# A change to a kernel

A Trainium2 kernel in raw Bass. Each change is traced through the code before it is run; then its result is given, and at the end why.

## The inputs

From the reference program:

~~~python
D_MODEL = 1024
BATCH = 1
SEQ = 128
DEPTH = 2
DEC_BATCH = 1
DEC_SEQ = 256
PAST_LEN = 128
GRID_W = 64
N_EVEN = (DEPTH + 1) // 2
N_ODD = DEPTH // 2
CHUNK = 128
Q_BLOCK = 128
RET_HEADS = 4
RET_DK = 128
RET_DV = 128
ML_HEADS = 4
ML_DK = 128
ML_DV = 128
GQA_HEADS = 8
GQA_KV_HEADS = 2
GQA_HD = 64
DIFF_HEADS = 4
DIFF_DH = 64
ROPE_THETA = 10000.0
PEER_HEADS = 8
N_KEYS = 128
N_EXPERTS = N_KEYS * N_KEYS
PK_DIM = 256
PK_TOPK = 16
PEER_BLOCK = 128
N_MOD = 6
ALPHA = (2 * DEPTH) ** 0.25
BETA = (8 * DEPTH) ** -0.25
LN_EPS = 1e-5
RMS_EPS = 1e-6
EVEN_WIDTHS = (RET_HEADS * RET_DK, RET_HEADS * RET_DK, RET_HEADS * RET_DV, RET_HEADS * RET_DV,
               ML_HEADS * ML_DK, ML_HEADS * ML_DK, ML_HEADS * ML_DV, ML_HEADS * ML_DV, 4 * ML_HEADS)
EVEN_IN = sum(EVEN_WIDTHS)
EVEN_MIX = RET_HEADS * RET_DV + ML_HEADS * ML_DV
ODD_IN = sum(ODD_WIDTHS)
ODD_MIX = GQA_HEADS * GQA_HD + DIFF_HEADS * 2 * DIFF_DH
~~~

The reference program's inputs, by name, type and shape:

~~~text
x_prompt: float32 [1, 128, 1024]
x_sample: float32 [1, 256, 1024]
state_ret: float32 [1, 1, 2, 4, 128, 128]
state_mlstm_C: float32 [1, 1, 2, 4, 128, 128]
state_mlstm_n: float32 [1, 1, 2, 4, 128]
state_mlstm_m: float32 [1, 1, 2, 4]
cache_gqa_k: float32 [1, 1, 128, 2, 64]
cache_gqa_v: float32 [1, 1, 128, 2, 64]
cache_diff_k: float32 [1, 1, 128, 4, 2, 64]
cache_diff_v: float32 [1, 1, 128, 4, 128]
c: float32 [1, 1024]
c_ctx: float32 [1024]
ada_w: float32 [2, 1024, 6144]
ada_b: float32 [2, 6144]
ln_g: float32 [2, 2, 1024]
ln_b: float32 [2, 2, 1024]
even_w_in: float32 [1, 1024, 4112]
even_b_gate: float32 [1, 16]
ret_decay_logit: float32 [1, 2, 4]
ret_gn_g: float32 [1, 512]
ml_gn_g: float32 [1, 512]
even_w_out: float32 [1, 1024, 1024]
odd_w_in: float32 [1, 1024, 2304]
q_norm_g: float32 [1, 64]
k_norm_g: float32 [1, 64]
diff_lambda: float32 [1, 4, 64]
diff_subln_g: float32 [1, 128]
odd_w_out: float32 [1, 1024, 1024]
peer_w_q: float32 [2, 1024, 2048]
peer_sub_keys: float32 [2, 2, 128, 128]
peer_u: float32 [2, 16384, 1024]
peer_v: float32 [2, 16384, 1024]
~~~

## The kernel

This version passes the check below. Parts that the changes do not touch are left out, as marked.

~~~python
from contextlib import ExitStack
import math
import numpy as np
import concourse.bass as bass
from concourse import mybir
from concourse.alu_op_type import AluOpType as ALU
F32 = mybir.dt.float32
F32R = mybir.dt.float32r
BF16 = mybir.dt.bfloat16
F16 = mybir.dt.float16
U32 = mybir.dt.uint32
ACT = mybir.ActivationFunctionType
AX = mybir.AxisListType.X
P = 128
# ... lines 15 to 17 left out
T = TT * P
# ... lines 19 to 21 left out
HW = H * P
GQ_HEADS, KV_HEADS, HD = 8, 2, 64
# ... lines 24 to 27 left out
CH = 512
# ... lines 29 to 46 left out
class Steps:
    def __init__(self, eng, sem):
        self.eng, self.sem, self.n = eng, sem, 0
    def mark(self, ins):
        self.n += 1
        ins.then_inc(self.sem, 1)
    def wait(self):
        self.eng.wait_ge(self.sem, self.n)
    def seq(self, ins):
        self.mark(ins)
        self.wait()
def build(nc, I, O):
# ... lines 59 to 76 left out
    with top:
# ... lines 78 to 105 left out
        def mod_add(dve, v, l, PM, a, b):
# ... lines 107 to 109 left out
            for part in (1, 4):
                if a <= part < b:
                    m = MOD[:, l, part * KB:(part + 1) * KB, :]
                    v.seq(dve.tensor_scalar_add(m, m, 1.0))
        def modulation():
            with ExitStack() as st:
                SLOTS = 4
                W = sb(st, "ada_w_ring", [P, SLOTS, KB, HALF_COLS])
                E = sb(st, "cond_e", [P, KB, 2])
# ... lines 119 to 189 left out
        def transpose_modulate(HT, l, first, split=None, ahead=(), COLS=None, gate=True):
            with ExitStack() as st:
                PT = ps(st, "xt_ps", [P, 4, CH])
# ... lines 193 to 199 left out
                def mod(part, kb, cond):
                    return MOD[:, l, part * KB + kb, cond:cond + 1]
# ... lines 202 to 254 left out
        def even_project(HT, HH, HL, W, w_in, QKT, RV, RG, MVA, MO, LI, FF, RT):
            DT, QD, KD, CD = RT
            with ExitStack() as st:
# ... lines 258 to 312 left out
                def _(pe):
                    for n in range(NCH):
# ... lines 315 to 317 left out
                        for i in range(items(n + 1) - items(n)):
# ... lines 319 to 321 left out
                            for k in range(KB):
                                for part, (w, h) in enumerate(((hi, HH), (hi, HL), (lo, HH))):
                                    at = dict(start=(k == 0 and part == 0), stop=(k == KB - 1 and part == 2))
# ... lines 325 to 357 left out
                def _(act):
# ... lines 359 to 415 left out
                    a.mark(act.activation(LI[:, :], PG[0:64, 0:T], ACT.Identity, bias=GB[0:64, :]))
                    a.mark(act.activation(FF[:, :], PG[64:P, 0:T], ACT.Identity, bias=GB[64:P, :]))
                    a.wait()
                @block.vector
                def _(dve):
# ... lines 421 to 431 left out
                    v.mark(dve.tensor_scalar_mul(LG[:, 2, :], LG[:, 1, :], -1.0))
# ... lines 433 to 435 left out
                    for n in range(2 * H):
                        keep = CST[:, C_KEEPF:C_KEEPF + P] if n < H else CST[:, C_KEEPB:C_KEEPB + P]
                        v.mark(dve.tensor_tensor(EX[:, n, :], EX[:, n, :], keep, ALU.mult))
# ... lines 439 to 457 left out
        def retention(QKT, RV, MIX, RT):
            DT, QD, KD, CD = RT
            with ExitStack() as st:
                S0 = sb(st, "state0", [P, 2, H, P])
                SU = sb(st, "state1", [P, 2, H, P])
                NS = sb(st, "prompt_state", [P, 2, H, P])
                AT = sb(st, "att_t", [P, 2, TT, P])
                QF = sb(st, "q_decayed", [P, 2, 2, 2, P])
                KR = sb(st, "k_decayed", [P, 2, 4, P])
                PA = ps(st, "att_ps", [P, 2, CH])
                PK = ps(st, "k_rows_ps", [P, 2, CH])
                PS = ps(st, "state_ps", [P, 2, CH])
# ... lines 470 to 518 left out
                def _(act):
                    def rows(h):
# ... lines 521 to 523 left out
                        for n, (t, d) in enumerate(KINDS):
                            ins = act.activation(KR[:, h % 2, n, :], PK[:, h % 2, t * P:(t + 1) * P], ACT.Copy,
                                                 scale=KD[:, d * H + h:d * H + h + 1])
                        ins.then_inc(k_rows, 1)
# ... lines 528 to 537 left out
                def _(dve):
                    def begin(h):
# ... lines 540 to 544 left out
                        for d in range(2):
                            ins = dve.tensor_tensor(QF[:, h % 2, d, :, :], QKT[:, h, P:T].rearrange("p (t l) -> p t l", t=2),
                                                    QD[:, d * H + h:d * H + h + 1, :].broadcast_to([P, 2, P]), ALU.mult)
                        ins.then_inc(q_dec, 1)
# ... lines 549 to 551 left out
                    for h in range(H):
                        dve.wait_ge(st_done, h + 1)
                        dve.tensor_copy(NS[:, :, h, :], PS[:, h % 2, 0:2 * P].rearrange("p (d e) -> p d e", d=2))
                        for d in range(2):
                            ins = dve.scalar_tensor_tensor(SU[:, d, h, :], S0[:, d, h, :], CD[:, d * H + h:d * H + h + 1],
                                                           PS[:, h % 2, (2 + d) * P:(3 + d) * P], ALU.mult, ALU.add)
                        ins.then_inc(st_taken, 1)
# ... lines 559 to 561 left out
        def fold_norm(dve, v, l, first, n):
            sc, sh = (MOD[:, l, (first + i) * KB:(first + i + 1) * KB, :] for i in (1, 0))
            g, b = (LNC[:, i, n, :].unsqueeze(2).broadcast_to([P, KB, 2]) for i in range(2))
            v.mark(dve.tensor_tensor(FOLD[:, 0, :, :], sc, g, ALU.mult))
            v.seq(dve.tensor_tensor(FOLD[:, 1, :, :], sc, b, ALU.mult))
            v.seq(dve.tensor_tensor(FOLD[:, 1, :, :], FOLD[:, 1, :, :], sh, ALU.add))
        def norm_tile(dve, v, f, t, S, root_in, root_out, scaled):
# ... lines 569 to 571 left out
            for i in range(2):
                v.mark(dve.bn_stats(S[1][:, i, :], x[:, i * CH:(i + 1) * CH]))
# ... lines 574 to 592 left out
        def fold_tile(act, PT, HT, t, turned, taken):
            c = COND[t]
            act.wait_ge(turned, t + 1)
            for kb in range(KB):
                ins = act.activation(HT[:, t, kb, :], PT[:, kb // 4, kb % 4 * P:(kb % 4 + 1) * P], ACT.Identity,
                                     scale=FOLD[:, 0, kb, c:c + 1], bias=FOLD[:, 1, kb, c:c + 1])
            ins.then_inc(taken, 1)
# ... lines 600 to 613 left out
        def out_project(MIX, MT, W, w_in, l, HH, HL, ahead, behind, RG=None):
            with ExitStack() as st:
                S = norm_tiles(st)
                HT = sb(st, "next_ht", [P, TT, KB, P])
# ... lines 618 to 622 left out
                PT = ps(st, "mix_t_ps", [P, 2, CH])
# ... lines 624 to 675 left out
                def _(dve):
                    v = Steps(dve, v_step)
                    fold_norm(dve, v, l, 3, 2 * l)
                    for t in range(TT if RG is not None else 0):
                        a, b = t * 2 * H, (t + 1) * 2 * H
                        for h in range(2 * H):
                            v.mark(dve.bn_stats(HS[:, a + h, :], MIX[:, t, h, :]))
                        v.wait()
                        for h in range(2 * H):
                            v.mark(dve.bn_aggr(HM[:, a + h, :], HS[:, a + h, :]))
# ... lines 686 to 689 left out
                        for h in range(2 * H):
                            m = MIX[:, t, h, :]
                            v.mark(dve.tensor_scalar(m, m, HM[:, a + h, 0:1], HR[:, a + h:a + h + 1], ALU.subtract, ALU.mult))
# ... lines 693 to 700 left out
                    for t in range(TT):
                        split_tile(dve, v, HT, HH, HL, t, x_taken)
        class Map:
            def __init__(self, base, size):
                self.base, self.size = base, size
            def at(self, name, offset, shape, dt=F32):
                n = math.prod(shape[1:]) * (2 if dt in (BF16, F16) else 4)
                assert offset % 32 == 0 and offset + n <= self.size, (name, offset, n, self.size)
                return nc.alloc_sbuf_tensor_at(unique(name), shape, dt, offset=self.base + offset)[(slice(None),) * len(shape)]
        EARLY = 64
        SEL_N = 2 * PH
        TAIL_N, GATE_N, LAST_N = (9, 3, 3, 4), T // 16, 5
        assert SEL_N + sum(TAIL_N) + GATE_N + LAST_N == EARLY
        def hidden_products(pe, PH_, UH, UL, HH, HL, n, uh, ul, g_done, h_done):
            pe.wait_ge(uh, n + 1)
            pe.wait_ge(ul, n + 1)
            if n >= 2:
                pe.wait_ge(g_done, n - 1)
            b = n % 2
            for k in range(KB):
                for part, (u, x) in enumerate(((UH, HH), (UH, HL), (UL, HH))):
                    mm = pe.matmul(PH_[:, b, 0:T], u[:, b, k * P:(k + 1) * P], x[:, k, :],
                                   start=(k == 0 and part == 0), stop=(k == KB - 1 and part == 2))
            mm.then_inc(h_done, 1)
        def peer_front(l, M, shared, ada):
            (HH, HL, U, UH, UL, HG, V0, W0, PH_, HD, u_in, uh, ul, h_done, g_done, v0_in, w0_in, WQ, KEY, wq_in, key_in) = shared
            with ExitStack() as st:
                WQH, WQL = (M.at(n, M.phase + o, [P, 2, KB, P], F32R) for n, o in (("wq_hi", 0), ("wq_lo", 8192)))
                o = M.phase + 16384
                take = {}
                for name, shape, dt in (("q_t", [P, 2, T], F32), ("scores", [P, 2, TT, N_KEYS], F32), ("scores_rest", [P, TT, N_KEYS], F32),
                                        ("key_top", [P, TT, SEL_N, TOPK], F32), ("key_at", [P, TT, SEL_N, TOPK], U32),
                                        ("key_at_b", [P, TT, SEL_N, TOPK], BF16), ("cand", [P, TT, 112], F32), ("cand_rest", [P, TT, 112], F32),
                                        ("top_v", [P, TT, PH, TOPK], F32), ("top_at", [P, TT, PH, TOPK], U32),
                                        ("is_digit", [P, PH * TOPK, TOPK], BF16), ("picked", [P, TT, 3, PH * TOPK], F32),
                                        ("gate_sum", [P, TT * PH], F32), ("iota_16", [P, TOPK], BF16), ("mod_rows", [P, 2, 256], F32),
                                        ("mod_pick", [P, 32], F32)):
                    if name.startswith("mod") and ada is None:
                        continue
                    n = -(-math.prod(shape[1:]) * (2 if dt in (BF16, F16) else 4) // 32) * 32
                    if o < M.wq and o + n > M.wq:
                        o = M.wq + 16384 + 1024
                    if name == "is_digit":
                        LN = M.at("ln_rows", o, [P, 2, D])
                    take[name] = M.at(name, o, shape, dt)
                    o += n
                (QT, S, SR, V, IX, IB, CA, CB, TV, TP, EQ, GS, SUM, IO) = (take[n] for n in (
                    "q_t", "scores", "scores_rest", "key_top", "key_at", "key_at_b", "cand", "cand_rest", "top_v", "top_at",
                    "is_digit", "picked", "gate_sum", "iota_16"))
                NT_ = TT * PH * TOPK
                DI = M.at("digits", M.wq, [P, 4, NT_], U32)
# ... lines 752 to 760 stand in the diff
                GD, GR = M.at("gate_twice", M.v0, [P, T, 2]), M.at("gate_rest", M.v0 + 3072, [P, P, 2])
                IOB = M.at("iota_b", M.phase + 69632, [P, P], F16)
                COLS = M.at("gate_cols", M.v0 + 4096, [P, KB, 2, P])
                (qh, ql, q_done, q_taken, s_done, s_taken, s_used, v_step, e_in, e_out, picked, turned, pk_taken, lr_ready,
                 w_done, w_taken) = (sem(st, n) for n in (
                    "wq_hi_ready", "wq_lo_ready", "q_done", "q_taken", "s_done", "s_taken", "s_used", "v_step", "e_in", "e_out",
                    "picked", "turned", "pick_taken", "one_hots_ready", "w_done", "w_taken"))
                v_gate, ln_in, x_step, x_back, cols_made, gate_rows, gate_taken = (sem(st, n) for n in (
                    "gate_split", "ln_rows_in", "x_step", "x_restored", "gate_cols_made", "gate_rows", "gate_taken"))
                hg_out = [sem(st, f"hidden_stored{n}") for n in range(2)]
                w_out = [sem(st, f"w_stored{n}") for n in range(2)]
                early = ExitStack()
                PQ = ps(early, "q_ps", [P, 2, CH])
                PS = ps(early, "score_ps", [P, CH])
                if ada is not None:
                    PIECES, HALVES, SLOTS = 4 * ADA_CH, 2 * ADA_CH, 4
                    AW = M.at("ada_w_ring", M.v0, [P, SLOTS, 4, 256])
                    ROW, PICK = take["mod_rows"], take["mod_pick"]
                    PR = ps(early, "mod_row_ps", [P, 2, CH])
                    PM = ps(early, "mod_ps", [P, N_MOD * KB * 2])
                    aw_in = [sem(st, f"ada_w_in{n}") for n in range(SLOTS)]
                    aw_used, row_done, row_ready, mod_turned, rows_zero, pick_made, mod_made = (sem(st, n) for n in (
                        "ada_w_used", "row_done", "row_ready", "mod_turned", "rows_zero", "pick_made", "mod_made"))
                early.close()
                PT = ps(st, "pick_ps", [P, CH])
                PW = ps(st, "spread_ps", [P, 4, CH])
                block = st.enter_context(nc.Block())
                def halves_by(b):
                    return min(3 * b + 3, 4 * ADA_CH) // 2
                def ada_piece(m):
                    half, kg = divmod(m, 2)
                    n, hf = divmod(half, 2)
                    return I["ada_w"][ada * ADA_CH + n][:, 4 * kg:4 * kg + 4, 256 * hf:256 * hf + 256]
                @block.sync
                def _(sp):
                    def wq_load(r):
                        sp.wait_ge(ql, 2 * (r - 2) + 2)
                        sp.dma_start(WQ[:, r % 2], I["peer_w_q"][l, r // 2][:, :, r % 2 * 256:r % 2 * 256 + 256]).then_inc(wq_in[r % 2], 16)
                    def u_load(c):
                        sp.wait_ge(ul, JC * (c - 1))
                        sp.dma_start(U[c % 2].rearrange("p j n -> p (j n)"), I["peer_u"][l, c].rearrange("p j k i -> p (j k i)")).then_inc(u_in[c % 2], 16)
                    def spill(m):
                        sp.wait_ge(g_done, 4 * m + 4)
                        sp.dma_start(HD[:, m], HG[:, m % 2]).then_inc(hg_out[m % 2], 16)
                    def store(g):
                        sp.wait_ge(w_taken, 8 * g + 8)
                        sp.dma_start(WD[:, g].rearrange("p j t -> p (j t)"), WS[:, g % 2].rearrange("p j t -> p (j t)")).then_inc(w_out[g % 2], 16)
                    if ada is not None:
                        for m in range(SLOTS):
                            sp.dma_start(AW[:, m], ada_piece(m)).then_inc(aw_in[m], 16)
                    sp.dma_start(LN[:, 0, :], spread(I["ln_g"][l, 0:1, :], D)).then_inc(ln_in, 16)
# ... lines 812 to 833 left out
                    sp.wait_ge(w_done, T // 4)
# ... lines 835 to 845 left out
                @block.tensor
                def _(pe):
                    def query(b):
                        pe.wait_ge(qh, b + 1)
                        pe.wait_ge(ql, b + 1)
                        if b >= 2:
                            pe.wait_ge(q_taken, b - 1)
                        for k in range(KB):
                            for part, (w, x) in enumerate(((WQH, HH), (WQH, HL), (WQL, HH))):
                                mm = pe.matmul(PQ[:, b % 2, 0:T], w[:, b % 2, k, :], x[:, k, :],
                                               start=(k == 0 and part == 0), stop=(k == KB - 1 and part == 2))
                        mm.then_inc(q_done, 1)
                    def scores(b):
                        pe.wait_ge(q_taken, b + 1)
                        if b == 0:
                            pe.wait_ge(key_in, 16)
                        else:
                            pe.wait_ge(s_taken, b)
                        for t in range(TT):
                            mm = pe.matmul(PS[:, t * P:(t + 1) * P], QT[:, b % 2, t * P:(t + 1) * P], KEY[:, b % 2, :], start=True, stop=True)
                        mm.then_inc(s_done, 1)
                    def mod_piece(m):
                        half, kg = divmod(m, 2)
                        pe.wait_ge(aw_in[m % SLOTS], 16 * (m // SLOTS + 1))
                        if kg == 0 and half >= 2:
                            pe.wait_ge(row_ready, half - 1)
                        for i in range(4):
                            mm = pe.matmul(PR[32 * i:32 * i + 2, half % 2, 0:256], CT[:, 4 * kg + i, :], AW[:, m % SLOTS, i, :],
                                           start=(kg == 0), stop=(kg == 1))
                        mm.then_inc(aw_used, 1)
                    def mod_turn(half):
                        pe.wait_ge(row_ready, half + 1)
                        for c in range(2):
                            at = (half * 2 + c) * 2
                            mm = pe.matmul(PM[:, at:at + 2], ROW[:, half % 2, c * P:(c + 1) * P], PICK[:, 0:2], start=True, stop=True)
                        mm.then_inc(mod_turned, 1)
                    def hidden(n):
                        hidden_products(pe, PH_, UH, UL, HH, HL, n, uh, ul, g_done, h_done)
                    def picks(t):
                        pe.wait_ge(picked, t + 1)
                        if t:
                            pe.wait_ge(pk_taken, t)
                        for kind in range(3):
                            mm = pe.transpose(PT[:, kind * P:(kind + 1) * P], GS[:, t, kind, :], ident)
                        mm.then_inc(turned, 1)
                    def gates(h):
                        pe.wait_ge(lr_ready, h + 1)
                        for q in range(4 * h, 4 * h + 4):
                            if q >= 4:
                                pe.wait_ge(w_taken, q - 3)
# ... lines 896 to 902 stand in the diff
                        c, half = divmod(r, 2)
                        if r == 0:
                            pe.wait_ge(cols_made, 1)
                            pe.wait_ge(pk_taken, TT)
                        else:
                            pe.wait_ge(gate_taken, r)
                        for kb in range(4):
                            mm = pe.matmul(PT[:, kb * P:(kb + 1) * P], COLS[:, 4 * half + kb, c, :], ident, start=True, stop=True)
                        mm.then_inc(gate_rows, 1)
                    if ada is not None:
                        pe.wait_ge(rows_zero, 2)
                        pe.wait_ge(pick_made, 1)
                    for b in range(SEL_N):
                        query(b)
                        if ada is not None:
                            mod_piece(3 * b)
                        if b:
                            scores(b - 1)
                        if ada is not None:
                            mod_piece(3 * b + 1)
                            for half in range(halves_by(b - 2) if b >= 2 else 0, halves_by(b - 1) if b else 0):
                                mod_turn(half)
                        hidden(b)
                        if ada is not None:
                            mod_piece(3 * b + 2)
                    scores(SEL_N - 1)
                    if ada is not None:
                        for half in range(halves_by(SEL_N - 2), HALVES):
                            mod_turn(half)
                    n = SEL_N
                    for t, few in enumerate(TAIL_N):
                        for _ in range(few):
                            hidden(n)
                            n += 1
                        if t < TT:
                            if t == 0:
                                pe.wait_ge(s_taken, SEL_N)
                            if t == 0 and ada is not None:
                                pe.wait_ge(mod_made, 1)
                            picks(t)
                    for h in range(GATE_N):
                        gates(h)
                        if h < 4:
                            gate_row(h)
                        hidden(n)
                        n += 1
                    for _ in range(LAST_N):
                        hidden(n)
                        n += 1
                @block.scalar
                def _(act):
# ... lines 954 to 984 left out
                    def pick_rows(t):
# ... lines 986 to 989 left out
                        act.activation(I1[:, at, :], PT[:, P:2 * P].unsqueeze(2).broadcast_to(twice), ACT.Copy)
                        act.activation(I2[:, at, :], PT[:, 2 * P:3 * P].unsqueeze(2).broadcast_to(twice), ACT.Copy).then_inc(pk_taken, 1)
                    def spread_rows(q):
                        act.wait_ge(w_done, q + 1)
# ... lines 994 to 996 left out
                        act.activation(WS[:, g % 2, :, 4 * k:4 * k + 4], PW[:, q % 4, :].rearrange("p (t j) -> p j t", t=4),
# ... lines 998 to 1023 left out
                    for h in range(GATE_N):
# ... lines 1025 to 1036 left out
                def _(dve):
# ... lines 1038 to 1046 left out
                    def top16(many):
                        for x, rest, top, at in many:
                            v.mark(dve.max(top[:, 0:8], x))
                        v.wait()
                        for x, rest, top, at in many:
                            v.mark(dve.max_index(at[:, 0:8], top[:, 0:8], x))
                        for x, rest, top, at in many:
                            v.mark(dve.match_replace(rest, top[:, 0:8], x, NEG))
                        v.wait()
                        for x, rest, top, at in many:
                            v.mark(dve.max(top[:, 8:16], rest))
                        v.wait()
                        for x, rest, top, at in many:
                            v.mark(dve.max_index(at[:, 8:16], top[:, 8:16], rest))
# ... lines 1061 to 1065 left out
                    def select_pairs(h):
                        v1, v2 = V[:, :, 2 * h, :], V[:, :, 2 * h + 1, :]
                        v.mark(dve.tensor_tensor(CA[:, :, 0:64].rearrange("p t (a b) -> p t a b", a=4),
# ... lines 1069 to 1072 left out
                                                v2[:, :, 0:4].unsqueeze(2).broadcast_to([P, TT, 12, 4]), ALU.add))
                        top16([(CA[:, t, :], CB[:, t, :], TV[:, t, h, :], TP[:, t, h, :]) for t in range(TT)])
                    def digits():
                        tp = TP[:, :, :, :].rearrange("p t h k -> p (t h k)")
                        v.mark(dve.tensor_single_scalar(DI[:, 0, :], tp, 4, ALU.logical_shift_right))
                        v.mark(dve.tensor_single_scalar(DI[:, 1, :], tp, 15, ALU.bitwise_and))
                        v.mark(dve.tensor_single_scalar(DI[:, 2, :], tp, 2, ALU.logical_shift_right))
                        v.mark(dve.tensor_single_scalar(DI[:, 3, :], tp, 3, ALU.bitwise_and))
                        v.mark(dve.tensor_scalar(HI[:, :], tp, 64.0, None, ALU.is_ge))
                        v.wait()
                    def digit_pairs():
                        v.mark(dve.scalar_tensor_tensor(DF[:, 0, :], DI[:, 2, :], -12.0, DI[:, 0, :], ALU.add, ALU.subtract))
                        v.mark(dve.tensor_tensor(DF[:, 1, :], DI[:, 3, :], DI[:, 1, :], ALU.subtract))
                        v.wait()
                        v.seq(dve.tensor_tensor(DF[:, :, :], DF[:, :, :], HI[:, :].unsqueeze(1).broadcast_to([P, 2, NT_]), ALU.mult))
                        twice = [P, 2, NT_, 2]
                        v.seq(dve.tensor_tensor(AB[:, :, :, :], DF[:, :, :].unsqueeze(3).broadcast_to(twice),
                                                DI[:, 0:2, :].unsqueeze(3).broadcast_to(twice), ALU.add))
                    def key_numbers(t, c):
                        if t == 0 and c == 0:
                            dve.wait_ge(x_back, TT)
                        v.seq(dve.tensor_tensor(EQ[:, :, :].rearrange("p n (a b) -> p n a b", b=2),
                                                AB[:, c, t * P:(t + 1) * P, :].unsqueeze(2).broadcast_to([P, P, TOPK // 2, 2]),
                                                IO[:, :].rearrange("p (a b) -> p a b", b=2).unsqueeze(1).broadcast_to([P, P, TOPK // 2, 2]),
                                                ALU.is_equal))
                        eq = EQ[:, :, :].rearrange("p (h k) a -> p h k a", h=PH)
                        v.seq(dve.tensor_tensor(eq, eq, IB[:, t, c:SEL_N:2, :].unsqueeze(2).broadcast_to([P, PH, TOPK, TOPK]), ALU.mult))
                    def key_sums(t, c):
                        ins = dve.tensor_reduce(GS[:, t, 1 + c, :], EQ[:, :, :], AX, ALU.add)
                        if c == 0:
                            v.seq(ins)
                        else:
                            ins.then_inc(picked, 1)
                            dve.wait_ge(picked, t + 1)
                    def softmax_in():
                        v.seq(dve.tensor_copy(SUM[:, :], TV[:, :, :, 0].rearrange("p t h -> p (t h)")))
                        tv = TV[:, :, :, :].rearrange("p t h k -> p (t h) k")
                        dve.tensor_tensor(tv, tv, SUM[:, :].unsqueeze(2).broadcast_to([P, TT * PH, TOPK]), ALU.subtract).then_inc(e_in, 1)
                    def softmax_out():
                        dve.wait_ge(x_back, TT)
                        dve.wait_ge(e_out, 1)
                        tv = TV[:, :, :, :].rearrange("p t h k -> p (t h) k")
                        v.seq(dve.tensor_reduce(SUM[:, :], tv, AX, ALU.add))
                        v.seq(dve.reciprocal(SUM[:, :], SUM[:, :]))
                        v.seq(dve.tensor_tensor(GS[:, :, 0, :].rearrange("p t (h k) -> p t h k", h=PH), TV[:, :, :, :],
                                                SUM[:, :].rearrange("p (t h) -> p t h", t=TT).unsqueeze(3).broadcast_to([P, TT, PH, TOPK]), ALU.mult))
                    def split_gate(t):
                        dve.wait_ge(pk_taken, t + 1)
                        at = slice(t * P, (t + 1) * P)
                        v.seq(dve.tensor_copy(G1[:, at, :], GD[:, at, :]))
                        v.seq(dve.tensor_tensor(GR[:, :, :], GD[:, at, :], G1[:, at, :], ALU.subtract))
# ... lines 1124 to 1141 stand in the diff
                        for n in range(2):
                            dve.memset(PR[:, n, :], 0.0).then_inc(rows_zero, 1)
                        dve.tensor_reduce(PICK[:, :], ident.rearrange("p (j c) -> p c j", j=4), AX, ALU.add).then_inc(pick_made, 1)
                    query_low(0)
                    query_low(1)
                    low_part(0)
                    v.mark(dve.tensor_copy(IO[:, :], iota[:, 0:TOPK]))
                    for b in range(SEL_N):
                        low_part(b + 1)
                        if b + 2 < SEL_N:
                            query_low(b + 2)
                        if b:
                            select_keys(b - 1)
                            if b % 2 == 0:
                                select_pairs(b // 2 - 1)
                    n = SEL_N + 1
                    low_part(n)
                    select_keys(SEL_N - 1)
                    low_part(n + 1)
                    select_pairs(PH - 1)
                    low_part(n + 2)
                    softmax_in()
                    digits()
                    low_part(n + 3)
                    v.seq(dve.tensor_copy(IB[:, :, :, :], IX[:, :, :, :]))
                    digit_pairs()
                    low_part(n + 4)
                    if ada is not None:
                        dve.wait_ge(mod_turned, HALVES)
                        mod_add(dve, v, ada, PM, 0, N_MOD)
                        dve.sem_inc(mod_made, 1)
                    softmax_out()
                    v.mark(dve.tensor_copy(IOB[:, :], iota))
                    n += 5
                    for t in range(TT):
                        for c in range(2):
                            key_numbers(t, c)
                            low_part(n)
                            n += 1
                            key_sums(t, c)
                            if c == 0:
                                low_part(n)
                                n += 1
                    low_part(n)
                    low_part(n + 1)
                    split_gate(0)
                    low_part(n + 2)
                    split_gate(1)
                    low_part(n + 3)
                    split_gate(2)
                    low_part(n + 4)
# ... lines 1193 to 1204 stand in the diff
        def peer_experts(l, M, shared, out, behind, next_h):
            (HH, HL, U, UH, UL, HG, V0, W0, PH_, HD, u_in, uh, ul, h_done, g_done, v0_in, w0_in, WQ, KEY, wq_in, key_in) = shared
            with ExitStack() as st:
                V1 = M.at("v_slot1", M.phase + 6144, [P, JC, D])
                W1 = M.at("w_ring1", M.phase + 22528, [P, T // TG, JC * TG])
                VH, VL = (M.at(n, M.phase + o, [P, 2, D], F32R) for n, o in (("v_hi", 28672), ("v_lo", 36864)))
                G, A = (M.at(n, M.phase + o, [P, 2, T]) for n, o in (("gelu", 45056), ("act", 48128)))
                AH, AL = (M.at(n, M.phase + o, [P, 2, T], F32R) for n, o in (("act_hi", 51200), ("act_lo", 54272)))
                LN = M.at("ln_rows", M.phase + 57344, [P, 2, D])
                S = (M.at("ln_tmp", M.phase + 65536, [P, D]), M.at("ln_stats", M.phase + 69632, [P, 2, 6]),
                     M.at("ln_moments", M.phase + 69696, [P, TT, 4]))
                LATE = N_KEYS - JC
                VHX, VLX = (M.at(n, o, [P, JC, D], F32R) for n, o in (("v_hi_late", M.u), ("v_lo_late", M.u + 16384)))
                AHX, ALX = (M.at(n, o, [P, JC, T], F32R) for n, o in (("act_hi_late", 0), ("act_lo_late", M.u + 32768)))
                HT = M.at("next_ht", M.phase + 6144, [P, TT, KB, P])
                NHH, NHL = next_h if out is None else (None, None)
                V, W = (V0, V1), (W0, W1)
                PO = ps(st, "out_ps", [P, TT, 2, CH])
                v_in, w_in = (v0_in, sem(st, "v_in1")), (w0_in, sem(st, "w_in1"))
                hg_in = [sem(st, f"hidden_in{n}") for n in range(2)]
                x_ready = sem(st, "x_ready")
                (row_in, v_step, vh, vl, a_made, a_done, o_done, root_in, root_out, x_out, f_done, scaled, normed, x_turned, x_taken) = (
                    sem(st, n) for n in ("row_in", "v_step", "vh_ready", "vl_ready", "a_made", "a_done", "o_done", "root_in", "root_out",
                                         "x_out", "f_done", "scaled", "normed", "x_turned", "x_taken"))
                block = st.enter_context(nc.Block())
                CHUNKS = N_KEYS // JC
                ORDER = [*range(EARLY // JC, CHUNKS), *range(EARLY // JC)]
                AT = {c: m for m, c in enumerate(ORDER)}
                BLOCKS = [JC * c + j for c in ORDER for j in range(JC)]
                PLACE = {n: o for o, n in enumerate(BLOCKS)}
                @block.sync
                def _(sp):
                    def load_v(m):
                        if m >= 2:
                            sp.wait_ge(vl, JC * (m - 1))
                        sp.dma_start(V[m % 2].rearrange("p j n -> p (j n)"), I["peer_v"][l, ORDER[m]].rearrange("p j d -> p (j d)")).then_inc(v_in[m % 2], 16)
                    def load_w(m):
                        if m >= 2:
                            sp.wait_ge(a_made, JC * (m - 1))
                        j = JC * ORDER[m]
                        sp.dma_start(W[m % 2], WD[:, :, j:j + JC, :].rearrange("p g j t -> p g (j t)")).then_inc(w_in[m % 2], 16)
                    def load_u(c):
                        sp.wait_ge(ul, JC * (c - 1))
                        sp.dma_start(U[c % 2].rearrange("p j n -> p (j n)"), I["peer_u"][l, c].rearrange("p j k i -> p (j k i)")).then_inc(u_in[c % 2], 16)
                    def load_hidden(c):
                        if c >= 2:
                            sp.wait_ge(a_made, JC * AT[c - 2] + JC)
                        sp.dma_start(HG[:, c % 2], HD[:, c]).then_inc(hg_in[c % 2], 16)
                    load_v(1)
                    load_w(1)
                    load_hidden(0)
# ... lines 1256 to 1274 left out
                def _(pe):
                    def hidden(n):
                        hidden_products(pe, PH_, UH, UL, HH, HL, n, uh, ul, g_done, h_done)
                    def outs(o, t):
                        ah, al, vh_, vl_ = (x[:, o % 2] for x in (AH, AL, VH, VL)) if o < LATE else (x[:, o - LATE] for x in (AHX, ALX, VHX, VLX))
                        for c in range(2):
                            for part, (a, x) in enumerate(((ah, vh_), (ah, vl_), (al, vh_))):
                                mm = pe.matmul(PO[:, t, c, :], a[:, t * P:(t + 1) * P], x[:, c * CH:(c + 1) * CH],
                                               start=(o == 0 and part == 0), stop=(o == N_KEYS - 1 and part == 2), skip_group_check=True)
# ... lines 1284 to 1385 left out
        def peer_buffers(l):
            M = Map(ROOM, nc.sbuf_usable_end - ROOM)
            M.u, M.picks, M.v0, M.phase = 36864, 86016, 93696, 110080
            M.wq = M.phase + 32768
# ... lines 1390 to 1403 left out
        def peer(l, buffers, out=None, behind=(), next_h=None):
            with ExitStack() as st:
# ... lines 1406 to 1409 left out
                V0 = M.at("v_slot0", M.v0, [P, JC, D])
                W0 = M.at("w_ring0", M.phase, [P, T // TG, JC * TG])
                HD = nc.dram_tensor(unique("hidden_early"), [P, EARLY // 4, 4, T], F32).ap()
# ... lines 1413 to 1418 left out
        def odd_project(HH, HL, W, w_in, Z, GS, LN, COLS):
            with ExitStack() as st:
# ... lines 1421 to 1457 left out
                def _(pe):
                    for n in range(NCH):
# ... lines 1460 to 1469 left out
                        for t in range(TT):
# ... lines 1471 to 1473 left out
                            for k in range(KB):
                                for part, (w, h) in enumerate(((hi, HH), (hi, HL), (lo, HH))):
                                    mm = pe.matmul(PJ[:, item % 4, 0:NW], h[:, k, t * P:(t + 1) * P], w[:, k, :],
                                                   start=(k == 0 and part == 0), stop=(k == KB - 1 and part == 2))
# ... lines 1478 to 1502 left out
                def _(dve):
# ... lines 1504 to 1513 left out
                    def norms():
                        dve.wait_ge(root_out, 1)
                        v.seq(dve.reciprocal(MS[:, :, :], MS[:, :, :]))
                        for t in range(TT):
                            z = Z[:, t, 0:NN * HD].rearrange("p (h e) -> p h e", h=NN)
                            v.seq(dve.tensor_tensor(z, z, MS[:, t, :].unsqueeze(2).broadcast_to([P, NN, HD]), ALU.mult))
                            for a, b, g in ((0, GQ_HEADS, 0), (GQ_HEADS, NN, 1)):
                                v.mark(dve.tensor_tensor(z[:, a:b, :], z[:, a:b, :],
                                                         QG[:, g * HD:(g + 1) * HD].unsqueeze(1).broadcast_to([P, b - a, HD]), ALU.mult))
                            v.wait()
                    def rotate():
                        dve.wait_ge(taken, TT * ROPE_CH)
                        for t in range(TT):
                            if t:
# ... lines 1528 to 1532 left out
                                for k, (half, table) in enumerate(((0, cos), (1, sin), (0, sin), (1, cos))):
                                    v.mark(dve.tensor_tensor(r[k], x[:, :, :, half, :], table, ALU.mult))
                                v.wait()
                                v.mark(dve.tensor_tensor(x[:, :, :, 0, :], r[0], r[1], ALU.subtract))
                                v.mark(dve.tensor_tensor(x[:, :, :, 1, :], r[2], r[3], ALU.add))
                                v.wait()
                            for g in range(2):
                                ins = dve.tensor_copy(GS[:, t, g * HD:(g + 1) * HD], Z[:, t, 512 + (1 - g) * HD:512 + (2 - g) * HD])
                                if g == 0:
                                    v.mark(ins)
                            ins.then_inc(rows_ready, 1)
# ... lines 1544 to 1555 left out
        def attend(Z, GS, MIX, ahead):
            with ExitStack() as st:
# ... lines 1558 to 1561 left out
                E = sb(st, "exp_s", [P, 2, 2, 3 * P])
# ... lines 1563 to 1565 left out
                SU = sb(st, "row_sum", [P, SB, 2])
# ... lines 1567 to 1572 left out
                PS = ps(st, "score_ps", [P, 2, 2, CH])
                PT = ps(st, "exp_t_ps", [P, 2, CH])
# ... lines 1575 to 1652 left out
                def _(act):
# ... lines 1654 to 1658 left out
                    def exps(n):
# ... lines 1660 to 1666 left out
                        for c in range(2):
                            ins = act.activation(E[:, n % 2, c, 0:m], PS[:, n % 2, c, 0:m], ACT.Exp, scale=HD ** -0.5,
                                                 bias=MX[:, n % 2, c:c + 1], accum_out=SU[:, n % SB, c:c + 1])
                        ins.then_inc(e_done, 1)
# ... lines 1671 to 1682 left out
                def _(dve):
# ... lines 1684 to 1700 left out
                    def heads(n):
# ... lines 1702 to 1708 left out
                        if u < 4:
                            v.mark(dve.tensor_scalar(MIX[:, t, u, 0:HD], PO[:, b, 0:HD], su[:, 0:1], None, ALU.mult))
# ... lines 1711 to 1723 left out
                    for t in range(TT):
                        v.mark(dve.tensor_tensor(SQ[:, t], MIX[:, t, 4:8, :], MIX[:, t, 4:8, :], ALU.mult))
# ... lines 1726 to 1734 left out
        def mlstm(QKT, MVA, MO, LI, FF, MIX, ahead):
            with ExitStack() as st:
                R = 64
                C0 = sb(st, "mstate0", [P, 2, H, P + 1])
                CU = sb(st, "mstate1", [P, 2, H, P + 1])
                NC = sb(st, "prompt_mstate", [P, 2, H, P + 1])
                LF, BB, CR, NM, EM = (sb(st, n, [R, T]) for n in ("log_f", "b_sum", "c_rows", "m_rows", "exp_m_rows"))
                MM = sb(st, "run_max", [R, T])
                ONE = sb(st, "ones", [R, P])
                SM = sb(st, "m_ends", [R, TT, 2])
                M0 = sb(st, "m0", [R, 1])
                COL = sb(st, "cols", [P, 2, TT, R])
                MC = sb(st, "m_cols", [P, 2 * H, TT, 2])
                WIN = sb(st, "w_in", [P, 4, H])
                WOLD = sb(st, "w_old", [P, 2, H])
                AM = sb(st, "att_masked", [P, 2, H, TT, P])
                EE = sb(st, "exp_w", [P, TT, 2, H, P])
                QS = sb(st, "q_scaled", [P, 2, 2, H, P])
                KW = sb(st, "k_weighed", [P, 2, 4, P])
# ... lines 1754 to 1756 left out
                PA = ps(st, "att_ps", [P, CH])
                PK = ps(st, "k_ps", [P, CH])
# ... lines 1759 to 1793 left out
                def _(pe):
                    pe.wait_ge(m_ready, 1)
                    pe.wait_ge(em_ready, 1)
                    for n, src in enumerate((CR, EM)):
                        for t in range(TT):
                            mm = pe.transpose(PK[:, (n * TT + t) * R:(n * TT + t + 1) * R], src[:, t * P:(t + 1) * P],
                                              CST[0:R, C_IDENT:C_IDENT + R])
                    mm.then_inc(cols_done, 1)
                    for n in range(2 * H):
                        mm = pe.matmul(PA[:, n * 6:(n + 1) * 6], CST[0:R, C_SEL + n * P:C_SEL + (n + 1) * P],
                                       SM[:, :, :].rearrange("p t j -> p (t j)"), start=True, stop=True)
                    mm.then_inc(small_done, 1)
                    for u, (t, d) in enumerate(UNITS):
                        if u >= 2:
                            pe.wait_ge(mb_taken, u - 1)
                        for h in range(H):
                            n = d * H + h
                            mm = pe.matmul(PB[:, u % 2, h * P:(h + 1) * P], CST[0:R, C_SEL + n * P:C_SEL + (n + 1) * P],
# ... lines 1812 to 1850 left out
                def _(act):
# ... lines 1852 to 1858 left out
                    a.mark(act.activation(WOLD[:, :, :], WOLD[:, :, :], ACT.Exp))
# ... lines 1860 to 1872 left out
                    for h in range(H):
# ... lines 1874 to 1876 left out
                        for n, (t, d) in enumerate(KINDS):
                            ins = act.activation(KW[:, h % 2, n, :], PK[:, t * P:(t + 1) * P], ACT.Copy, scale=WIN[:, n, h:h + 1])
                        ins.then_inc(k_rows, 1)
                @block.vector
                def _(dve):
# ... lines 1882 to 1889 left out
                    for t, d in UNITS:
                        v.mark(dve.tensor_tensor_scan(rows(BB, t, d), ONE[32 * d:32 * d + H, :], rows(LF, t, d), 0.0, ALU.mult, ALU.add))
                    v.wait()
                    v.seq(dve.tensor_tensor(CR[:, :], LI[:, :], BB[:, :], ALU.subtract))
                    for t, d in ((0, 0), (0, 1), (1, 0), (2, 1), (2, 0), (1, 1)):
# ... lines 1895 to 1902 left out
                        v.mark(dve.tensor_copy(SM[r, t, 0:1], last(MM, t)))
# ... lines 1904 to 1906 left out
                    dve.tensor_copy(COL[:, :, :, :], PK[:, 0:6 * R].rearrange("p (n t r) -> p n t r", n=2, t=TT)).then_inc(cols_ready, 1)
# ... lines 1908 to 1928 left out
                    for h in range(H):
                        dve.wait_ge(att_done, h + 1)
                        for d in range(2):
                            keep = CST[:, (C_KEEPB if d else C_KEEPF):(C_KEEPB if d else C_KEEPF) + P]
                            ins = dve.tensor_tensor(AM[:, d, h, :, :], PA[:, 0:T].rearrange("p (t l) -> p t l", t=TT),
                                                    keep.unsqueeze(1).broadcast_to([P, TT, P]), ALU.mult)
                        ins.then_inc(att_taken, 1)
# ... lines 1936 to 1947 left out
                    for h in range(H):
                        dve.wait_ge(cu_done, h + 1)
                        dve.tensor_copy(NC[:, :, h, :], PC[:, 0, 0:2 * (P + 1)].rearrange("p (d e) -> p d e", d=2))
                        for d in range(2):
                            ins = dve.scalar_tensor_tensor(CU[:, d, h, :], C0[:, d, h, :], WOLD[:, d, h:h + 1],
                                                           PC[:, 1, d * (P + 1):(d + 1) * (P + 1)], ALU.mult, ALU.add)
                        ins.then_inc(cu_taken, 1)
                    for n in range(TT * H):
# ... lines 1956 to 1966 left out
                        v.mark(dve.tensor_tensor(MIX[:, t, H + h, :], HB[:, b, :], MO[:, t, h * P:(h + 1) * P], ALU.mult))
                    v.wait()
        modulation()
        with ExitStack() as ev:
            HT = sb(ev, "HT", [P, KB, T])
            QKT = sb(ev, "qk_t", [P, 4 * H, T])
# ... lines 1973 to 2001 left out
        with ExitStack() as od:
            HT = sb(od, "HT", [P, KB, T])
            HH, HL = next_h
            room = sb(od, "h_room", [P, 2 * KB * T])
            Z = sb(od, "odd_rows", [P, TT, 2304])
            GS = sb(od, "gk_swapped", [P, TT, P])
# ... lines 2008 to 2039 left out
        at = pos[t * P:(t + 1) * P]
# ... lines 2041 to 2049 left out
def layout(**a):
    a = {k: np.asarray(v) for k, v in a.items()}
    w = a["even_w_in"][0]
    part = [w[:, n * HW:(n + 1) * HW] for n in range(8)]
# ... lines 2054 to 2056 left out
    d = {
# ... lines 2058 to 2063 left out
        "even_w": chunked(np.concatenate([part[n] for n in (0, 1, 4, 5, 2, 3, 6, 7)], axis=1), EVEN_CH),
# ... lines 2065 to 2100 left out
    I = {n: nc.dram_tensor(f"in_{n}", v.shape, mybir.dt.from_np(v.dtype), kind="ExternalInput").ap()
         for n, v in arrays.items()}
# ... lines 2103 to 2111 left out
~~~

## The check

Each version is built for the chip and then run in the instruction-level simulator with its race detector on. The run must end, and the outputs must be finite and agree with the reference within bounds. A version can fail by a data race, a semaphore race, a deadlock, NaN or inf, wrong values, a read of memory that it has not written, or a refusal by the build. The simulator fills memory that was never written with NaN and refuses most reads of bytes that still belong to an earlier tile. The race detector takes semaphore waits and drains, with what follows from them, as order. Queue order serves between TensorE's matmuls and transposes, except in the row-tile case below; on another engine it does not order a compute instruction's write after an earlier compute instruction's read, whatever the distance. It also counts as data races, when nothing orders them, two engines on one PSUM bank and 32-partition quadrant, reads included; two matmuls from different row tiles of one tiling mode into one bank and quadrant; and two Pool instructions in which different Q7 cores both read or both write the same 16 partitions, the cores being counted from each operand's start partition. A wait on an engine's compute instruction covers its earlier compute instructions. Most reads of SBUF or PSUM bytes last written under another tensor's name are refused, padding included.

## Change 1, to the kernel above

~~~diff
--- before.py
+++ after.py
@@ -752,9 +752,8 @@
                 DF = M.at("digit_diff", M.wq + 6144, [P, 2, NT_])
                 HI = M.at("is_rest", M.wq + 9216, [P, NT_])
                 AB = M.at("digit_b", M.wq + 10752, [P, 2, NT_, 2], BF16)
-                L = M.at("first_one_hot", M.phase, [P, 2, 16, P], F16)
-                RM = M.at("second_one_hot", M.phase + 8192, [P, 16, P], F16)
-                R = M.at("second_gated", M.phase + 12288, [P, 2, 2, 16, P], F16)
+                L = M.at("first_one_hot", M.phase, [P, 3, 16, P], F16)
+                R = M.at("second_gated", M.phase + 12288, [P, 3, 2, 16, P], F16)
                 WS = M.at("spread", M.phase + 36864, [P, 2, P, TG])
                 I1, I2, G1, G2 = (M.at(n, M.picks + 1536 * i, [P, T, 2], F16) for i, n in enumerate(
                     ("first_at", "second_at", "gate_hi", "gate_lo")))
@@ -896,7 +895,7 @@
                             for k in range(4):
                                 tok = 4 * (q % 4) + k
                                 for part in range(2):
-                                    mm = pe.matmul(PW[:, q % 4, k * P:(k + 1) * P], L[:, h % 2, tok, :], R[:, h % 2, part, tok, :],
+                                    mm = pe.matmul(PW[:, q % 4, k * P:(k + 1) * P], L[:, h % 3, tok, :], R[:, h % 3, part, tok, :],
                                                    start=(part == 0), stop=(part == 1))
                             mm.then_inc(w_done, 1)
                     def gate_row(r):
@@ -1124,18 +1123,18 @@
                         dve.tensor_copy(G2[:, at, :], GR[:, :, :]).then_inc(v_gate, 1)
                         dve.wait_ge(v_gate, t + 1)
                     def one_hots(h):
-                        if h >= 2:
-                            dve.wait_ge(w_done, 4 * (h - 2) + 4)
+                        if h >= 3:
+                            dve.wait_ge(w_done, 4 * (h - 3) + 4)
                         at = slice(16 * h, 16 * h + 16)
                         shape = [P, 16, P // 2, 2]
                         pairs = lambda x: x.rearrange("p t (a b) -> p t a b", b=2)
                         each = lambda x: x[:, at, :].unsqueeze(2).broadcast_to(shape)
                         keys = IOB[:, :].rearrange("p (a b) -> p a b", b=2).unsqueeze(1).broadcast_to(shape)
-                        v.mark(dve.tensor_tensor(pairs(RM[:, :, :]), each(I2), keys, ALU.is_equal))
-                        dve.tensor_tensor(pairs(L[:, h % 2]), each(I1), keys, ALU.is_equal)
+                        v.mark(dve.tensor_tensor(pairs(R[:, h % 3, 1]), each(I2), keys, ALU.is_equal))
+                        dve.tensor_tensor(pairs(L[:, h % 3]), each(I1), keys, ALU.is_equal)
                         v.wait()
                         for part, g in enumerate((G1, G2)):
-                            ins = dve.tensor_tensor(pairs(R[:, h % 2, part]), pairs(RM[:, :, :]), each(g), ALU.mult)
+                            ins = dve.tensor_tensor(pairs(R[:, h % 3, part]), pairs(R[:, h % 3, 1]), each(g), ALU.mult)
                         ins.then_inc(lr_ready, 1)
                         dve.wait_ge(lr_ready, h + 1)
                     if ada is not None:
@@ -1193,12 +1192,13 @@
                     n += 5
                     assert n == SEL_N + sum(TAIL_N) + 1
                     one_hots(0)
+                    one_hots(1)
                     for h in range(GATE_N):
                         if n < EARLY + 2:
                             low_part(n)
                             n += 1
-                        if h + 1 < GATE_N:
-                            one_hots(h + 1)
+                        if h + 2 < GATE_N:
+                            one_hots(h + 2)
                     while n < EARLY + 2:
                         low_part(n)
                         n += 1
~~~

### Trace

1. The hunks in order.
   - Declarations: `L` grows from 2 to 3 slots at `M.phase`. `RM` disappears. `R` grows from 2 to 3 slots at `M.phase + 12288`.
   - PE `gates`: slot index `h % 2` becomes `h % 3` for both operands.
   - DVE `one_hots`: the guard becomes `h >= 3` with `w_done` at `4 * (h - 3) + 4`. The second one-hot goes to `R[:, h % 3, 1]`, and the two gating multiplies read it from there.
   - DVE tail: `one_hots(1)` is issued up front, and the loop issues `one_hots(h + 2)`.

2. Sizes. One F16 block [16, 128] is 4096 bytes per partition. `L` takes 3 × 4096 = 12288, offsets 0 to 12288, ending where `R` starts. `R` takes 3 × 8192 = 24576, offsets 12288 to 36864, ending where `WS` starts. The three do not overlap one another.

3. What older data lies under the new bytes of `R`, 28672 to 36864? With T = 384 (GATE_N = T // 16, and EARLY = 16 + 19 + T/16 + 5 = 64 gives 24), the walk from 16384 is: `q_t` to 19456, `scores` to 22528, `scores_rest` to 24064, `key_top` to 27136, `key_at` to 30208, `key_at_b` to 31744. `cand` would pass `M.wq` at 32768 and moves to 50176. `DI` occupies 32768 to 38912. Of these, `R[:, 2]` lies over part of `key_at`, all of `key_at_b`, and the start of `DI`. Is any of these still needed at `one_hots(2)`? `IB` is last read in `key_numbers` under `v.seq`. `DI` is last read in `digit_pairs`, also under `v.seq`. Both precede `split_gate`, and those are DVE reads that DVE itself has waited for. This closes.

4. `L[:, 2]`, 8192 to 12288, lies where `RM` lay, over `WQL`. The PE queries that read `WQL` precede the scores, the `picks` and `pk_taken`, and `split_gate` waits `pk_taken`. `R[:, 1]`, 20480 to 28672, is now written a little earlier, but its older tenants `scores`, `scores_rest` and `key_top` are finished with before `digits` and `select_pairs` end. This closes as well.

5. Slot reuse against PE. For h = 0, 1, 2 there is no wait and each takes a fresh slot. For h = 3 the wait is `w_done` >= 4, which is q = 0 to 3 of `gates(0)`, the last reader of slot 0. For h = 12 it is 40, the end of `gates(9)`, slot 0. For h = 23 it is 84, the end of `gates(20)`, slot 2. PE uses the same `h % 3` and waits `lr_ready` h + 1. The counts match.

6. Could the deeper lookahead deadlock? DVE enters the tail with n = 16 + 19 + 1 = 36, and PE enters `gates(0)` with n = 35. In iteration h DVE does `low_part(36 + h)`, then `one_hots(h + 2)`, which for h = 1 needs `gates(0)`. `gates(0)` needs `lr_ready` 1, given before the loop. `gates(h - 1)` needs `one_hots(h - 1)`, issued in iteration h - 3, and before it `hidden(33 + h)`, whose low half was produced in iteration h - 3. The chain goes backwards in both queues, and the last call is `one_hots(23)` at h = 21. The body of `low_part` is left out, but what it must wait for likely lies earlier too. No cycle appears.

7. Inside `one_hots(h)`, writes and reads in order for h = 0:
   - `v.mark(dve.tensor_tensor(pairs(R[:, h % 3, 1]), each(I2), keys, ALU.is_equal))` writes 16384 to 20480.
   - `dve.tensor_tensor(pairs(L[:, h % 3]), ...)` writes 0 to 4096.
   - `v.wait()` covers the marked first write, so the next reads of it are ordered. `L` is not read by DVE.
   - The multiply for part 0 reads `R[:, 0, 1]` at 16384 to 20480 and writes `R[:, 0, 0]` at 12288 to 16384.
   - The multiply for part 1 reads `R[:, 0, 1]` and writes `R[:, 0, 1]`, the same 16384 to 20480.
   - Only then `ins.then_inc(lr_ready, 1)`, on part 1, and `dve.wait_ge(lr_ready, h + 1)`.

8. Is part 1's write ordered after part 0's read? The loop body is one line, `ins = dve.tensor_tensor(...)`, with no `v.seq`, mark or wait between the trips. The only wait follows part 1. Before the change both trips read `RM` and wrote two disjoint halves of `R`, so no wait was needed there. Now part 1 overwrites the source of part 0. The check's race detector takes waits and drains as order, and on an engine other than TensorE it does not let queue order place a write after an earlier read. The Trainium skill's VectorE page likewise says the pipeline flush after a DVE instruction is not a data-visibility fence and calls for a semaphore on same-engine read-after-write; on the reverse order it gives no guarantee. Nothing else can supply the edge, since both instructions sit back to back on one queue. The two accesses therefore conflict unordered, at h = 0 and every later h up to 23.

9. Part 1's own overlap, reading and writing `R[:, h % 3, 1]` with identical patterns, is elementwise in place, a form other lines use, such as `tensor_tensor(eq, eq, ...)`. The `v.seq` around those lines orders separate instructions. By values alone, part 0 gets the one-hot times G1 and part 1 the one-hot times G2, so the numbers would be right if the instructions ran one after the other.

10. Operand legality: F16 tiles in SBUF, the same shapes and broadcasts as before, and start offsets that are multiples of 4096. Every slot is fully written under the name `R` or `L` before PE reads it, so no foreign bytes are read.

11. Weighing. Space, slot counts, lookahead and older tenants all close. The write-after-read between the two gating multiplies is on every schedule and in every call of `one_hots`. It needs no special timing, because order is judged by waits. The forecast is a data race reported on the `second_gated` buffer on the Vector engine, at the first `one_hots` call.

Verdict before the run: it fails with a data race (chance of passing: 4 in 100).

### Result

The version passed the check. It also gave the right result on a Trainium2 chip.

## Why change 1 passed

A near version failed with a data race:

~~~text
RaceCondition: Single-core race (core 0)
WRITE(v_slot0_1_3128) without proper synchronization with prior op READ(second_one_hot_1_3154) which is DVE instruction #862, but this WRITE is only synchronized with DVE instructions through #853. The current op is SDMA packets on HWDGE queue of SP (qSPDynamicHW) engines 0,1,2,3,4,5,6,7,8,9,10,11,12,13,14,15 (#134 on engine 0).
Prior Instruction I-8311 : DVE TensorTensor out=[dt.float16@second_gated_1_3155_set+2048:[[12288, 128], [1, 2048]]] in=[dt.float16@second_one_hot_1_3154_set:[[2048, 128], [1, 2048]], dt.float16@gate_lo_1_3160_set+192:[[768, 128], [2, 16], [0, 64], [1, 2]]] op=AluOpType.mult  update:S[one_hots_ready_1]++1
[cut]
~~~

From that version to this one:

~~~diff
--- before.py
+++ after.py
@@ -754,5 +754,4 @@
                 AB = M.at("digit_b", M.wq + 10752, [P, 2, NT_, 2], BF16)
                 L = M.at("first_one_hot", M.phase, [P, 3, 16, P], F16)
-                RM = M.at("second_one_hot", M.v0 + 12288, [P, 16, P], F16)
                 R = M.at("second_gated", M.phase + 12288, [P, 3, 2, 16, P], F16)
                 WS = M.at("spread", M.phase + 36864, [P, 2, P, TG])
@@ -1132,9 +1131,9 @@
                         each = lambda x: x[:, at, :].unsqueeze(2).broadcast_to(shape)
                         keys = IOB[:, :].rearrange("p (a b) -> p a b", b=2).unsqueeze(1).broadcast_to(shape)
-                        v.mark(dve.tensor_tensor(pairs(RM[:, :, :]), each(I2), keys, ALU.is_equal))
+                        v.mark(dve.tensor_tensor(pairs(R[:, h % 3, 1]), each(I2), keys, ALU.is_equal))
                         dve.tensor_tensor(pairs(L[:, h % 3]), each(I1), keys, ALU.is_equal)
                         v.wait()
                         for part, g in enumerate((G1, G2)):
-                            ins = dve.tensor_tensor(pairs(R[:, h % 3, part]), pairs(RM[:, :, :]), each(g), ALU.mult)
+                            ins = dve.tensor_tensor(pairs(R[:, h % 3, part]), pairs(R[:, h % 3, 1]), each(g), ALU.mult)
                         ins.then_inc(lr_ready, 1)
                         dve.wait_ge(lr_ready, h + 1)
~~~

The riskiest new access is the second gating multiply, which writes `R[:, h % 3, 1]` in place just after the first has read it, with no wait between them. The check accepted this and the chip's result was right. What admits the pair is not printed; likely the detector records the second multiply's own read of those bytes as the last read. The first read of the one-hot is ordered by `v.wait()`.

Keeping the one-hot in `R[:, h % 3, 1]` also keeps it out of V's slot. In the near version RM stood at `M.v0 + 12288`, 4096 bytes long. `V0` starts at `M.v0` and reaches `M.phase`, 16384 bytes later, so RM was its last quarter. The message shows the `v_slot0` write meeting DVE #862, a read of RM, while ordered only through #853. The `gate_lo` offset of 192 elements is 6 × 16 tokens × 2, so the reader is `one_hots(6)`. The load likely starts once the gate columns are consumed; its wait is in lines left out.

In this version `R` ends at `M.phase + 36864`, where `WS` begins. Slot reuse is held by `dve.wait_ge(w_done, 4 * (h - 3) + 4)`. The rule comes from the message: the overwriting DMA must be synchronized with the last DVE read.

The trace in hindsight. Step 8 went wrong, and step 11 ranked it certain "on every schedule". It said "Nothing else can supply the edge" and took the check's statement about queue order to cover two adjacent Vector multiplies whose second also reads the bytes it overwrites. The run did not report that pair, so that statement, read literally, does not predict this run. Step 9 had already noted that the second multiply reads and writes identical patterns, but it did not weigh that against step 8. The VectorE page reports stale data for a read after a write; it measures nothing for a write after a read, so citing it gave no support for a fault. The Trainium skill's PSUM page calls the engine's queue strict FIFO.

The counts in steps 2 to 6 hold on recount: `L` to 12288, `R` to 36864, `key_at_b` to 31744, `DI` to 38912, the `w_done` values 4, 40 and 84, and the lookahead without a cycle. Step 4 left `key_at`, 27136 to 30208, out of the older tenants of `R[:, 1]`; its last read, the copy into `IB`, is under `v.seq` before `split_gate`, so the step's conclusion stands.

To carry over. When a scratch tile is folded into its output on the Vector engine, check the wait before the first read, the slot-reuse wait, and every later tenant's load over the chosen bytes. An in-place elementwise multiply after an earlier read of the same bytes on that engine passed in this case, so the missing wait alone did not justify a certain race.
